# A change to a kernel

A Trainium2 kernel in raw Bass. Each change is traced through the code before it is run; then its result is given, and at the end why.

## The inputs

From the reference program:

~~~python
D_MODEL = 1024
BATCH = 1
SEQ = 1024
DEPTH = 1
GRID_W = 64
CTX_LEN = 256
D_SSD = D_MODEL
SSD_HEADDIM = 64
SSD_HEADS = D_SSD // SSD_HEADDIM
SSD_GROUPS = 4
SSD_HEADS_PER_GROUP = SSD_HEADS // SSD_GROUPS
SSD_STATE = 128
CONV_W = 5
CHUNK = 128
CONV_DIM = D_SSD + 2 * SSD_GROUPS * SSD_STATE
D_FOURIER = D_MODEL // 2
FOURIER_GROUPS = 4
FOURIER_CH = D_FOURIER // FOURIER_GROUPS
D_MIX = D_SSD + D_FOURIER
D_PROJ = D_SSD + CONV_DIM + 2 * SSD_HEADS + D_FOURIER
N_EXPERT_GROUPS = 4
EXPERTS_PER_GROUP = 8
N_EXPERTS = N_EXPERT_GROUPS * EXPERTS_PER_GROUP
TOP_K_INNER = 2
D_EXPERT = D_MODEL // 2
EXPERT_BLOCK = 128
EPS = 1e-6
SSM_WIDTH = D_MODEL // 2
SSM_GROUP_CH = 16
SSM_GROUPS = SSM_WIDTH // SSM_GROUP_CH
SSM_STATE = 64
SGU_WIDTH = D_MODEL // 2
SGU_HEADS = 8
SGU_HEAD_DIM = SGU_WIDTH // SGU_HEADS
SGU_CHUNK = 128
IN_WIDTH = SSM_WIDTH + 2 * SGU_WIDTH
N_GROUPS = 4
N_EXPERTS_2 = N_GROUPS * EXPERTS_PER_GROUP
TOP_K = 2
D_FF_EXPERT = D_MODEL // 2
def setup_inputs(seed=0):
    out = dict(first_inputs(seed))
    for name, value in second_inputs(seed + 1).items():
        if name != "x":
            out[name + "_2"] = value
    return out
def setup_inputs(seed=0):
    import zlib
    import numpy as np
    out = dict(_drawn_inputs(seed))
    spreads = {}
    factors = {}
    for name, (base, spread) in spreads.items():
        noise = np.random.default_rng([zlib.crc32(name.encode()), seed]).standard_normal(out[name].shape)
        drawn = base * np.exp(spread * noise) if base else spread * noise
        out[name] = jnp.asarray(drawn.astype(out[name].dtype))
    for name, factor in factors.items():
        out[name] = (out[name] * factor).astype(out[name].dtype)
    return out
~~~

## The kernel

This version passes the check below. Parts that the changes do not touch are left out, as marked.

~~~python
import math
from contextlib import ExitStack
import concourse.bass as bass
from concourse import mybir
P = 128
D = 1024
SEQ = 1024
T = SEQ // P
J = D // P
N_EXPERTS = 32
SB = 64
PAIR = P + SB
NPAIR = 32
EPS = 1e-6
# ... lines 15 to 21 stand in the diff
I32 = mybir.dt.int32
# ... lines 23 to 26 left out
def bc(ap, n, axis):
    wide = ap.unsqueeze(axis)
# ... lines 29 to 31 left out
def moe_phase(nc, tag, x_in, mod, norm_w, w_rg, b_rg, w_re, b_re, w_gate, w_up, w_down, yrows, pool_dma, keep):
    xr_dram = nc.dram_tensor(f"{tag}_xr", (SEQ, D), F32, kind="Internal").ap()
    blk_dram = nc.dram_tensor(f"{tag}_blk", (1, 4 * NPAIR), I32, kind="Internal").ap()
    x_t = x_in.rearrange("(t p) d -> t p d", p=P)
    xr_t = xr_dram.rearrange("(t p) d -> t p d", p=P)
    NE, NG = w_gate.shape[0], w_re.shape[0]
# ... lines 38 to 44 stand in the diff
            return ctx.enter_context(nc.sbuf_tensor(f"{tag}_{name}", shape, dt))
        def sem(name):
            return ctx.enter_context(nc.semaphore(f"{tag}_{name}"))
        def kept(name, shape, dt=F32):
            return keep.enter_context(nc.sbuf_tensor(f"{tag}_{name}", shape, dt))
        X, ident = kept("X", [P, T, D]), kept("ident", [P, P])
        gate1, gate2, ss, rstd = (kept(n, [P, T]) for n in ("gate1", "gate2", "ss", "rstd"))
        pos1, pos2 = kept("pos1", [P, T], I32), kept("pos2", [P, T], I32)
        NB = NPAIR + 2
        NHI = NB * PAIR // SB
        WF = J // 2 * NF
        idx_a, idx_b, out_a, out_b = (sb(n, [P, NB], I32) for n in ("idxa", "idxb", "outa", "outb"))
# ... lines 57 to 70 stand in the diff
            def sb2(name, shape, dt=F32):
                return c2.enter_context(nc.sbuf_tensor(f"{tag}_{name}", shape, dt))
            def ps2(name, shape, dt=F32):
                return c2.enter_context(nc.psum_tensor(f"{tag}_{name}", shape, dt))
# ... lines 75 to 85 left out
            SU = sb2("SU", [P, P])
            ones = sb2("ones", [P, P])
            iota_e = sb2("iota_e", [P, NE])
            iota_p = sb2("iota_p", [P, 1])
            tokf = sb2("tokf", [P, T])
            iota_s = sb2("iota_s", [P, NHI])
# ... lines 92 to 120 left out
            half, npair, over, gain = (sb2(n, [P, 1]) for n in ("half", "npair", "over", "gain"))
# ... lines 122 to 124 left out
            posf = sb2("posf", [P, T])
# ... lines 126 to 132 stand in the diff
            ps_l = ps2("ps_l", [P, T, 64])
# ... lines 134 to 139 stand in the diff
            s_sh = sem("sh")
# ... lines 141 to 146 left out
            s_xs = sem("xs")
# ... lines 148 to 153 left out
            s_M = sem("M")
# ... lines 155 to 161 stand in the diff
                @block.sync
                def _(sp):
                    for t in range(T):
                        sp.dma_start(X[:, t, :], x_t[t]).then_inc(s_x[t], 16)
                        if t == 0:
                            sp.dma_start(srow[:, :], mod[4 * D:5 * D].partition_broadcast(P)).then_inc(s_par, 16)
                            sp.dma_start(nrow[:, :], norm_w.partition_broadcast(P)).then_inc(s_par, 16)
                        if t == 1:
                            sp.dma_start(shrow[:, :], mod[3 * D:4 * D].partition_broadcast(P)).then_inc(s_sh, 16)
# ... lines 171 to 174 left out
                    sp.dma_start(br[:, NG:NG + NE], b_re.rearrange("g e -> (g e)").partition_broadcast(P)).then_inc(s_br, 16)
# ... lines 176 to 184 stand in the diff
                def _(pool):
                    nc.gpsimd.iota(iota_e[:, :], [[1, NE]], base=0, channel_multiplier=0,
                                   allow_small_or_imprecise_dtypes=True).then_inc(s_const, 1)
                    nc.gpsimd.iota(iota_p[:, :], [[0, 1]], base=0, channel_multiplier=1,
# ... lines 189 to 197 left out
                    nc.gpsimd.memset(ones[:, :], 1.0).then_inc(s_const, 1)
                    pool.wait_ge(s_const, 7)
                    nc.gpsimd.affine_select(out=SU[:, :], in_=ones[:, :], compare_op=ALU.is_gt, fill=0.0, base=0,
                                            pattern=[[1, P]], channel_multiplier=-1).then_inc(s_const, 1)
                    nc.gpsimd.affine_select(out=ident[:, :], in_=ones[:, :], compare_op=ALU.is_equal, fill=0.0,
                                            base=0, pattern=[[1, P]], channel_multiplier=-1).then_inc(s_const, 1)
# ... lines 204 to 214 stand in the diff
                                                 bounds_check=SEQ - 1, oob_is_err=False).then_inc(s_xb[0], 16)
                    nc.gpsimd.indirect_dma_start(x_b[:, :], None, xr_half,
                                                 bass.IndirectOffsetOnAxis(ap=idx_b[:, 0:1], axis=0),
                                                 bounds_check=2 * SEQ - 1, oob_is_err=False).then_inc(s_xb[1], 16)
# ... lines 219 to 250 left out
                def _(pe):
# ... lines 252 to 287 left out
                    pe.wait_ge(s_step, 2)
                    busy(12)
                    pe.wait_ge(s_step, 3)
                    busy(24)
                    for k in range(2):
                        b = [dict(start=(k == 0 and t == 0), stop=(k == 1 and t == T - 1)) for t in range(T)]
                        pe.wait_ge(s_pos, k + 1)
                        for t in range(T):
                            blocks = oh[:, k, t, :].rearrange("p (i c) -> p c i", c=3)
# ... lines 297 to 302 stand in the diff
                    def link(ins):
                        n[0] += 1
                        ins.then_inc(s_d, 1)
                        v.wait_ge(s_d, n[0])
# ... lines 307 to 433 left out
                    nc.vector.tensor_scalar(idx_a[:, :], ps_f[:, 0, :], float(PAD), None, ALU.add).then_inc(s_fi, 1)
                    nc.vector.tensor_scalar(idx_b[:, :], ps_f[:, 1, :], 2.0, upper[:, 0:1], ALU.mult, ALU.add).then_inc(s_fi, 1)
# ... lines 436 to 438 left out
                    link(nc.vector.tensor_reduce(idf[:, 3:4], early[:, :], AX.X, ALU.add))
                    link(nc.vector.tensor_tensor(isbig[:, :], iota_p[:, :], n_big, ALU.is_lt))
                    link(nc.vector.tensor_tensor(idf[:, 0:1], idf[:, 0:1], idf[:, 3:4], ALU.subtract))
                    link(nc.vector.scalar_tensor_tensor(out=idf[:, 0:1], in0=idf[:, 0:1], scalar=isbig[:, 0:1], in1=idf[:, 3:4],
                                                        op0=ALU.mult, op1=ALU.add))
# ... lines 444 to 455 stand in the diff
    blk_dram = nc.dram_tensor(f"{tag}_blk", (1, 4 * NPAIR), I32, kind="Internal").ap()
    out_t = x_out.rearrange("(t p) d -> t p d", p=P)
    xr_t = xr_dram.rearrange("(t p) d -> t p d", p=P)
    NE, NG = w_gate.shape[0], w_re.shape[0]
# ... lines 460 to 466 stand in the diff
            return ctx.enter_context(nc.sbuf_tensor(f"{tag}_{name}", shape, dt))
        def sem(name):
            return ctx.enter_context(nc.semaphore(f"{tag}_{name}"))
        X = sb("X", [P, T, D])
        ident = sb("ident", [P, P])
        NB = NPAIR + 2
        NHI = NB * PAIR // SB
        gate1, gate2, ss, rstd = (sb(n, [P, T]) for n in ("gate1", "gate2", "ss", "rstd"))
        pos1, pos2 = sb("pos1", [P, T], I32), sb("pos2", [P, T], I32)
        idx_a, idx_b, out_a, out_b = (sb(n, [P, NB], I32) for n in ("idxa", "idxb", "outa", "outb"))
        WF = J // 2 * NF
        RXS = 4
        alloc, programs = mix
        with ExitStack() as products_only:
            mixed, mixed_bytes = alloc(products_only, tag)
# ... lines 482 to 495 stand in the diff
            size = [4 * (D + D // 2 + 12 * WF)]
            def sb2(name, shape, dt=F32):
                size[0] += 4 * math.prod(shape[1:])
                return c2.enter_context(nc.sbuf_tensor(f"{tag}_{name}", shape, dt))
            def ps2(name, shape, dt=F32):
                return c2.enter_context(nc.psum_tensor(f"{tag}_{name}", shape, dt))
# ... lines 502 to 506 left out
            nbig, nsml, thr, bend, send, bst, sst, sbase, bbase, early = (
# ... lines 508 to 514 stand in the diff
            xs = sb2("xs", [P, RXS, D])
# ... lines 516 to 521 left out
            SU, ones = sb2("SU", [P, P]), sb2("ones", [P, P])
            iota_e, iota_p = sb2("iota_e", [P, NE]), sb2("iota_p", [P, 1])
            tokf, iota_s = sb2("tokf", [P, T]), sb2("iota_s", [P, NHI])
            at_a, at_b = sb2("at_a", [P, NB]), sb2("at_b", [P, NB])
# ... lines 526 to 531 left out
            acc = ps2("acc", [P, 2, D])
            ps_t = ps2("ps_t", [P, J, P])
# ... lines 534 to 544 stand in the diff
                nc, tag, c2, sem, mixed, xs, X, acc, s_mm, s_y, s_x)
            with nc.Block() as block:
                @block.sync
                def _(sp):
                    mix_load(sp)
                    sp.dma_start(srow[:, :], mod[4 * D:5 * D].partition_broadcast(P)).then_inc(s_par, 16)
                    sp.dma_start(nrow, norm_w.partition_broadcast(P)).then_inc(s_par, 16)
                    sp.dma_start(shrow[:, :], mod[3 * D:4 * D].partition_broadcast(P)).then_inc(s_sh, 16)
# ... lines 553 to 559 left out
                    mix_residual(sp, T - 1)
# ... lines 561 to 575 stand in the diff
                def _(pool):
                    nc.gpsimd.iota(iota_e[:, :], [[1, NE]], base=0, channel_multiplier=0,
                                   allow_small_or_imprecise_dtypes=True).then_inc(s_const, 1)
                    nc.gpsimd.iota(iota_p[:, :], [[0, 1]], base=0, channel_multiplier=1,
# ... lines 580 to 588 left out
                    nc.gpsimd.memset(ones[:, :], 1.0).then_inc(s_const, 1)
                    pool.wait_ge(s_const, 7)
                    nc.gpsimd.affine_select(out=SU[:, :], in_=ones[:, :], compare_op=ALU.is_gt, fill=0.0, base=0,
                                            pattern=[[1, P]], channel_multiplier=-1).then_inc(s_const, 1)
                    nc.gpsimd.affine_select(out=ident[:, :], in_=ones[:, :], compare_op=ALU.is_equal, fill=0.0,
                                            base=0, pattern=[[1, P]], channel_multiplier=-1).then_inc(s_const, 1)
# ... lines 595 to 606 stand in the diff
                                                 bounds_check=SEQ - 1, oob_is_err=False).then_inc(s_xb[0], 16)
                    nc.gpsimd.indirect_dma_start(x_b[:, :], None, xr_half,
                                                 bass.IndirectOffsetOnAxis(ap=idx_b[:, 0:1], axis=0),
                                                 bounds_check=2 * SEQ - 1, oob_is_err=False).then_inc(s_xb[1], 16)
# ... lines 611 to 638 left out
                def _(pe):
# ... lines 640 to 642 left out
                    def turn(u):
# ... lines 644 to 682 left out
                    pe.wait_ge(s_step, 1)
                    busy(12)
                    pe.wait_ge(s_step, 2)
                    busy(24)
                    for k in range(2):
                        b = [dict(start=(k == 0 and t == 0), stop=(k == 1 and t == T - 1)) for t in range(T)]
                        pe.wait_ge(s_pos, k + 1)
                        for t in range(T):
                            blocks = oh[:, k, t, :].rearrange("p (i c) -> p c i", c=3)
# ... lines 692 to 697 stand in the diff
                    def link(ins):
                        n[0] += 1
                        ins.then_inc(s_d, 1)
                        v.wait_ge(s_d, n[0])
# ... lines 702 to 832 left out
                    nc.vector.tensor_scalar(idx_a[:, :], ps_f[:, 0, :], float(PAD), None, ALU.add).then_inc(s_fi, 1)
                    nc.vector.tensor_scalar(idx_b[:, :], ps_f[:, 1, :], 2.0, upper[:, 0:1], ALU.mult, ALU.add).then_inc(s_fi, 1)
# ... lines 835 to 838 left out
                    link(nc.vector.tensor_tensor(isbig[:, :], iota_p[:, :], n_big, ALU.is_lt))
                    link(nc.vector.tensor_tensor(idf[:, 0:1], idf[:, 0:1], idf[:, 3:4], ALU.subtract))
                    link(nc.vector.scalar_tensor_tensor(out=idf[:, 0:1], in0=idf[:, 0:1], scalar=isbig[:, 0:1], in1=idf[:, 3:4],
                                                        op0=ALU.mult, op1=ALU.add))
# ... lines 843 to 854 stand in the diff
    def alloc(to, tag):
        wh, wl = (to.enter_context(nc.sbuf_tensor(f"{tag}_{n}", [P, K, D], F32R)) for n in ("wh", "wl"))
        mh, ml = (to.enter_context(nc.sbuf_tensor(f"{tag}_{n}", [P, K, SEQ], F32R)) for n in ("mh", "ml"))
        grow = to.enter_context(nc.sbuf_tensor(f"{tag}_grow", [P, D], F32))
        return (wh, wl, mh, ml, grow), 4 * (2 * K * D + 2 * K * SEQ + D)
    def programs(nc, tag, ctx, sem, mixed, ring, X, acc, s_mm, s_y, s_x):
# ... lines 861 to 885 left out
        def step(t, k):
# ... lines 887 to 893 left out
        def first(pe):
# ... lines 895 to 916 left out
def moe_tail(nc, tag, sem, X, x_a, ident, ss, rstd, gate1, gate2, pos1, pos2, yrows, s_ga, final_w, out_t):
    NF = D // 2
    with ExitStack() as c2:
        def sb2(name, shape, dt=F32):
            return c2.enter_context(nc.sbuf_tensor(f"{tag}_{name}", shape, dt))
# ... lines 922 to 927 left out
        acc = c2.enter_context(nc.psum_tensor(f"{tag}_cacc", [P, 4, D], F32))
        s_mm = sem("cmm")
        s_row = sem("row")
# ... lines 931 to 938 left out
        with nc.Block() as block:
# ... lines 940 to 951 left out
                def link(ins):
                    n[0] += 1
                    ins.then_inc(s_v, 1)
                    v.wait_ge(s_v, n[0])
# ... lines 956 to 997 left out
            def _(sp):
                sp.dma_start(frow[:, :], final_w.partition_broadcast(P)).then_inc(s_row, 16)
                for t in range(T):
# ... lines 1001 to 1007 stand in the diff
    assert WF == JF // 2 * D and D == 2 * NF
    with ExitStack() as ctx:
        def sb(name, shape, dt=F32):
            return ctx.enter_context(nc.sbuf_tensor(f"{tag}_{name}", shape, dt))
        def ps(name, shape):
            return ctx.enter_context(nc.psum_tensor(f"{tag}_{name}", shape, F32))
# ... lines 1014 to 1019 stand in the diff
        hT_ah, hT_al = sb("hTah", [P, JF, P], F32R), sb("hTal", [P, JF, P], F32R)
        ring_h, ring_l = sb("ringh", [P, 2, WF], F32R), sb("ringl", [P, 2, WF], F32R)
        y_a, y_b = sb("yra", [P, D]), sb("yrb", [P, NF])
        g2a, g2b = sb("g2a", [P, D]), sb("g2b", [P, NF])
        ps_x = ps("ps_x", [P, J, P])
        ps_ga, ps_ua = ps("ps_ga", [P, NF]), ps("ps_ua", [P, NF])
        ps_b = ps("ps_b", [P, 2, HF])
# ... lines 1027 to 1033 stand in the diff
        s_wh, s_wl, s_ring, s_xTh, s_hTl = (sem(k) for k in ("wh", "wl", "ring", "xTh", "hTl"))
        s_ya, s_yb, s_one, s_g2 = (sem(k) for k in ("yca", "ycb", "one", "g2"))
        y_half = yrows.rearrange("s (h d) -> (s h) d", h=2)
        def pairs(eng):
            return eng.value_load(blk_dram[0:1, 2:3], min_val=2, max_val=NPAIR)
        with nc.Block() as block:
            @block.sync
            def _(sp):
                n = pairs(sp)
# ... lines 1043 to 1075 stand in the diff
                def scatter(i, idx, row, dst, y, s_y, r, rows):
                    pool.wait_ge(s_y, i + 2)
                    pool.sem_inc(s_one, 1)
                    nc.gpsimd.tensor_copy(row[:, :], idx[:, bass.ds(i, 1)]).then_inc(s_to[r], 1)
                    pool.wait_ge(s_to[r], i + 1)
# ... lines 1081 to 1096 stand in the diff
                def rows_a(turn):
                    pe.wait_ge(s_xb[0], 16 * turn + 16)
                    pe.wait_ge(s_xTb, turn)
                    for j in range(J):
                        last = nc.tensor.transpose(ps_x[:, j, :], x_a[:, j::J], ident[:, :])
                    last.then_inc(s_xta, 1)
                def rows_b(turn):
                    pe.wait_ge(s_xb[1], 16 * turn + 16)
                    pe.sem_inc(s_one, 1)
# ... lines 1106 to 1162 left out
                with pe.Fori(0, n) as i:
# ... lines 1164 to 1188 left out
                        down_b(i, h)
# ... lines 1190 to 1196 stand in the diff
                act.sem_inc(s_sila, 1)
                def high(p, h):
                    nc.scalar.activation(ring_h[:, h, :], w_a[p][:, h * WF:(h + 1) * WF], ACT.Copy).then_inc(s_wh, 1)
# ... lines 1200 to 1205 stand in the diff
                        act.wait_ge(s_ring, 6 * i + h + 1)
# ... lines 1207 to 1209 left out
                    act.wait_ge(s_wa[2], 16 * i + 16)
# ... lines 1211 to 1216 left out
                    act.wait_ge(s_wa[0], 16 * i + 32)
                    act.wait_ge(s_ring, 6 * i + 5)
                    high(0, 0)
                    act.wait_ge(s_ring, 6 * i + 6)
# ... lines 1221 to 1227 stand in the diff
                    v.wait_ge(s_xt, turn + 2)
                    nc.vector.tensor_copy(xT[:, :, :], ps).then_inc(s_xT, 1)
                def wide_T(turn):
                    v.wait_ge(s_xta, turn + 2)
                    nc.vector.tensor_copy(xT_ah[:, :, :], ps_x[:, :, :]).then_inc(s_xTh, 1)
                    v.wait_ge(s_xTh, turn + 1)
                    nc.vector.tensor_tensor(xT_al[:, :, :], ps_x[:, :, :], xT_ah[:, :, :].bitcast(F32), ALU.subtract).then_inc(s_xTa, 1)
                def low(p, h, q):
# ... lines 1236 to 1246 stand in the diff
                    low(2, 0, 6 * i + 4)
# ... lines 1248 to 1259 left out
                    wide_T(i + 1)
# ... lines 1261 to 1271 stand in the diff
class Chain:
# ... lines 1273 to 1279 left out
def mod_phase(nc, rows, w, b, out):
# ... lines 1281 to 1283 left out
    with ExitStack() as ctx:
        cs = ctx.enter_context(nc.sbuf_tensor("mod_c", [P, n_r, J], F32))
        sg = ctx.enter_context(nc.sbuf_tensor("mod_s", [P, n_r, J], F32))
        row = ctx.enter_context(nc.sbuf_tensor("mod_r", [P, G3, 512], F32))
        ring = ctx.enter_context(nc.sbuf_tensor("mod_ring", [P, R, NQ4, 512], F32))
        acc = ctx.enter_context(nc.psum_tensor("mod_acc", [P, G3, 512], F32))
        s_w = [ctx.enter_context(nc.semaphore(f"mod_w{r}")) for r in range(R)]
        s_c, s_b, s_silu, s_mm, s_row, s_out = (ctx.enter_context(nc.semaphore(f"mod_{k}"))
# ... lines 1292 to 1333 left out
def mod_tiles(nc, ctx, parts, acc):
# ... lines 1335 to 1340 left out
    row = ctx.enter_context(nc.sbuf_tensor("mt_row", [P, NG, 512], F32))
    ring = ctx.enter_context(nc.sbuf_tensor("mt_ring", [P, R, NQ4, 512], F32))
    s_w = [ctx.enter_context(nc.semaphore(f"mt_w{r}")) for r in range(R)]
    s_c, s_b, s_mm, s_row, s_out = (ctx.enter_context(nc.semaphore(f"mt_{k}"))
# ... lines 1345 to 1395 left out
    src, w, b, out = part
    R, NA, MC = ring.shape[1], macc.shape[1], ring.shape[2]
    n_c, n = w.shape[1] // MC, MC // NQ4
    s_w = [ctx.enter_context(nc.semaphore(f"{tag}_w{r}")) for r in range(R)]
# ... lines 1400 to 1468 left out
    order = [(0, 0), (1, 0), (0, 1), (0, 2), (1, 1), (1, 2)]
# ... lines 1470 to 1476 left out
        def sb(name, shape, dt_=F32):
            return ctx.enter_context(nc.sbuf_tensor(f"xp_{name}", shape, dt_))
        def sem(name):
            return ctx.enter_context(nc.semaphore(f"xp_{name}"))
# ... lines 1481 to 1484 left out
        rows = sb("rows", [NROW, P])
# ... lines 1486 to 1498 left out
        first = [min(J * NMC, s) for s in (0, 5, 10, 15, 20, 24, 28, 32)]
# ... lines 1500 to 1514 left out
        acc = ctx.enter_context(nc.psum_tensor("xp_acc", [P, 4, 512], F32))
# ... lines 1516 to 1518 left out
        s_to = [sem(f"to{r}") for r in range(4)]
        s_o = [sem(f"o{r}") for r in range(RO)]
        s_one, s_mask, s_cin, s_ct, s_cw, s_par, s_col, s_din = (
            sem(k) for k in ("one", "mask", "cin", "ct", "cw", "par", "col", "din"))
        s_sq, s_var, s_sd, s_rstd, s_xs, s_tr, s_nev, s_th, s_tl = (
            sem(k) for k in ("sq", "var", "sd", "rstd", "xs", "tr", "nev", "th", "tl"))
# ... lines 1525 to 1554 left out
                def weights(n):
                    c0, nc_ = columns(n)
                    if n >= 2:
                        sp.wait_ge(s_lo, n - 1)
                    sp.dma_start(raw[:, n % 2, :, 0:nc_], w_v[:, :, c0:c0 + nc_]).then_inc(s_raw[n % 2], 16)
# ... lines 1560 to 1922 left out
        def sb(name, shape):
            return ctx.enter_context(nc.sbuf_tensor(f"ss_{name}", shape, F32))
        def ps(name, shape):
            return ctx.enter_context(nc.psum_tensor(f"ss_{name}", shape, F32))
        def sem(name):
            return ctx.enter_context(nc.semaphore(f"ss_{name}"))
# ... lines 1929 to 2171 left out
    C, NB = G * P, 2
    CB = C // NB
    with ExitStack() as ctx:
        def sb(name, shape):
            return ctx.enter_context(nc.sbuf_tensor(f"fo_{name}", shape, F32))
        def ps(name, shape):
            return ctx.enter_context(nc.psum_tensor(f"fo_{name}", shape, F32))
        def sem(name):
            return ctx.enter_context(nc.semaphore(f"fo_{name}"))
# ... lines 2181 to 2193 left out
        s_in, s_rt, s_w, s_cw, s_u, s_ev, s_v, s_g, s_o, s_oe, s_ol = (
            sem(k) for k in ("in", "rt", "w", "cw", "u", "ev", "v", "g", "o", "oe", "ol"))
# ... lines 2196 to 2311 left out
        for u, (src, _, _) in enumerate(units):
# ... lines 2313 to 2329 left out
        def sb(name, shape, dt_=F32):
            return ctx.enter_context(nc.sbuf_tensor(f"{tag}_{name}", shape, dt_))
        def sem(name):
            return ctx.enter_context(nc.semaphore(f"{tag}_{name}"))
# ... lines 2334 to 2338 left out
        acc = ctx.enter_context(nc.psum_tensor(f"{tag}_acc", [P, TH, D], F32))
# ... lines 2340 to 2471 left out
        ident = top.enter_context(nc.sbuf_tensor("x1_ident", [P, P], F32))
# ... lines 2473 to 2475 left out
            def sb(name, shape):
                return mid.enter_context(nc.sbuf_tensor(f"x1_{name}", shape, F32))
# ... lines 2478 to 2521 left out
        acc = ctx.enter_context(nc.psum_tensor("mg_acc", [P, 4, 2, 512], F32))
# ... lines 2523 to 2586 left out
    X, ident, gate1, gate2, ss1, rstd1, pos1, pos2, s_ga = combine
    NF = D // 2
    U0, A0, G0 = M2, 2 * M2, 3 * M2
    L0 = G0 + 2 * D // P
    NCH, NB = L0 + M2, G0 + 2
# ... lines 2592 to 2597 left out
    order = [(0, 0), (1, 0), (0, 1), (1, 1)] + [(n, g) for n in range(2, NCH) for g in range(2)]
# ... lines 2599 to 2611 left out
        def sb(name, shape, dt_=F32, to=ctx):
            return to.enter_context(nc.sbuf_tensor(f"xq_{name}", shape, dt_))
        def sem(name):
            return ctx.enter_context(nc.semaphore(f"xq_{name}"))
# ... lines 2616 to 2627 left out
        acc = ctx.enter_context(nc.psum_tensor("xq_acc", [P, 4, 512], F32))
# ... lines 2629 to 2636 left out
        def weights(sp, n):
            if n >= 2:
                sp.wait_ge(s_lo, n - 1)
            sp.dma_start(raw[:, n % 2, 0:rows_of(n), :], source(n)).then_inc(s_raw[n % 2], 16)
# ... lines 2641 to 3413 left out
        pool_dma = [ctx.enter_context(nc.semaphore(f"pool_dma{k}")) for k in range(2 * POOL_DMA_SEMAPHORES)]
# ... lines 3415 to 3417 left out
    yrows = nc.dram_tensor("yrows", (NPAIR * PAIR, D), F32, kind="Internal").ap()
# ... lines 3419 to 3455 left out
~~~

## The check

Each version is built for the chip and then run in the instruction-level simulator with its race detector on. The run must end, and the outputs must be finite and agree with the reference within bounds. A version can fail by a data race, a semaphore race, a deadlock, NaN or inf, wrong values, a read of memory that it has not written, or a refusal by the build. The simulator fills memory that was never written with NaN and refuses most reads of bytes that still belong to an earlier tile.

## Change 1, to the kernel above

~~~diff
--- before.py
+++ after.py
@@ -15,7 +15,7 @@
 NEG = -1e30
 ROUND = 1.5 * 2.0 ** 23
 TINY = 1e-37
-POOL_DMA_SEMAPHORES = 8
+POOL_DMA_SEMAPHORES = 11
 PAD = 4 * SEQ
 F32 = mybir.dt.float32
 F32R = mybir.dt.float32r
@@ -38,7 +38,7 @@
     EG = NE // NG
     NF = w_gate.shape[2]
     JF = NF // P
-    s_xb, s_ga, s_ys = pool_dma[0:2], pool_dma[2:6], pool_dma[6:8]
+    s_xb, s_ga, s_ys, s_wa = pool_dma[0:2], pool_dma[2:6], pool_dma[6:8], pool_dma[8:11]
     xr_half = xr_dram.rearrange("s (h d) -> (s h) d", h=2)
     with ExitStack() as ctx:
         def sb(name, shape, dt=F32):
@@ -57,14 +57,12 @@
         x_a, x_b = sb("xa", [P, D]), sb("xb", [P, D // 2])
         w_a = [sb(f"wa{p}", [P, 2 * WF]) for p in range(3)]
         w_b = [sb(f"wb{p}", [P, WF]) for p in range(6)]
-        s_wa = [sem(f"wa{p}") for p in range(3)]
+        idx_w, first = sb("idxw", [P, NB], I32), sb("first", [P, 1], I32)
         s_wb = [sem(f"wb{p}") for p in range(6)]
-        ga_dram, ua_dram = (w.rearrange("e (p j) f -> e p (j f)", j=J) for w in (w_gate, w_up))
+        wide = [w.rearrange("e (p j) f -> (e p) (j f)", j=J) for w in (w_gate, w_up)]
+        wide.append(w_down.rearrange("e (p c) d -> (e p) (c d)", c=JF))
         gb_dram, ub_dram = (w.rearrange("e (h p j) f -> e h p (j f)", h=2, j=J // 2) for w in (w_gate, w_up))
-        da_dram = w_down.rearrange("e (p c) d -> e p (c d)", c=JF)
         db_dram = w_down.rearrange("e (h p c) d -> e h p (c d)", h=2, c=2)
-        def piece_a(e, p):
-            return (ga_dram, ua_dram, da_dram)[p][e]
         def piece_b(e, p):
             return (gb_dram, ub_dram)[p // 2][e][p % 2] if p < 4 else db_dram[e][p - 4]
         with ExitStack() as c2:
@@ -126,7 +124,8 @@
             early = sb2("early", [P, NE])
             later = sb2("later", [P, 1])
             isbig, upper, back = (sb2(n, [P, 1]) for n in ("isbig", "upper", "back"))
-            at_a, at_b, pad_a, pad_b = (sb2(n, [P, NB]) for n in ("at_a", "at_b", "pad_a", "pad_b"))
+            at_a, at_b, pad_a, pad_b, spread, weight, again = (
+                sb2(n, [P, NB]) for n in ("at_a", "at_b", "pad_a", "pad_b", "spread", "weight", "again"))
             idf = sb2("idf", [P, 4])
             ids = sb2("ids", [P, 4], I32)
             ps_t = ps2("ps_t", [P, 2, J, P])
@@ -134,6 +133,7 @@
             ps_q = ps2("ps_q", [P, 2, 512])
             ps_r, ps_c = (ps_q[:, 0, h * T * NE:(h + 1) * T * NE].rearrange("p (t e) -> p t e", e=NE) for h in range(2))
             ps_f = ps_q[:, 1, 0:2 * NB].rearrange("p (c i) -> p c i", c=2)
+            ps_e = ps_q[:, 0, 0:NB]
             s_x = [sem(f"x{i}") for i in range(T)]
             s_par = sem("par")
             s_wr, s_br, s_wrc = sem("wr"), sem("br"), sem("wrc")
@@ -155,7 +155,7 @@
             s_rank = sem("rank")
             s_pos = sem("pos")
             s_blk = sem("blk")
-            s_ft, s_fi, s_step, s_zero = sem("ft"), sem("fi"), sem("step"), sem("zero")
+            s_ft, s_fi, s_step, s_zero, s_spread, s_we = (sem(k) for k in ("ft", "fi", "step", "zero", "spread", "we"))
             s_st = sem("st")
             s_sr = [sem(f"sr{r}") for r in range(RXS)]
             with nc.Block() as block:
@@ -176,9 +176,8 @@
                     for t in range(T):
                         sp.wait_ge(s_xs, t + 1)
                         sp.dma_start(xr_t[t], xs[:, t % RXS, :]).then_inc(s_sr[t % RXS], 16)
-                    for w, s_w, ps in ((w_a, s_wa, (0, 1)), (w_b, s_wb, range(4)), (w_a, s_wa, (2,)), (w_b, s_wb, (4, 5))):
-                        for p in ps:
-                            sp.dma_start(w[p][:, :], piece_a(0, p) if w is w_a else piece_b(1, p)).then_inc(s_w[p], 16)
+                    for p in range(6):
+                        sp.dma_start(w_b[p][:, :], piece_b(1, p)).then_inc(s_wb[p], 16)
                     for r in range(RXS):
                         sp.wait_ge(s_sr[r], 16 * (T // RXS))
                 @block.gpsimd
@@ -204,11 +203,17 @@
                     pool.wait_ge(s_wr, 32)
                     nc.gpsimd.tensor_copy(wr[:, :, 0:NG], wrg[:, :, :]).then_inc(s_wrc, 1)
                     nc.gpsimd.tensor_copy(wr[:, :, NG:NG + NE].rearrange("p j (g e) -> p g j e", g=NG), wre[:, :, :, :]).then_inc(s_wrc, 1)
+                    nc.gpsimd.iota(first[:, :], [[0, 1]], base=0, channel_multiplier=1).then_inc(s_zero, 1)
+                    pool.wait_ge(s_xs, T)
+                    pool.wait_ge(s_zero, 1)
+                    for p in range(3):
+                        nc.gpsimd.indirect_dma_start(w_a[p][:, :], None, wide[p],
+                                                     bass.IndirectOffsetOnAxis(ap=first[:, 0:1], axis=0)).then_inc(s_wa[p], 16)
                     nc.gpsimd.memset(x_a[:, :], 0.0).then_inc(s_zero, 1)
                     nc.gpsimd.memset(x_b[:, :], 0.0).then_inc(s_zero, 1)
                     for r in range(RXS):
                         pool.wait_ge(s_sr[r], 16 * (T // RXS))
-                    pool.wait_ge(s_zero, 2)
+                    pool.wait_ge(s_zero, 3)
                     pool.wait_ge(s_fi, 2)
                     nc.gpsimd.indirect_dma_start(x_a[:, :], None, xr_dram,
                                                  bass.IndirectOffsetOnAxis(ap=idx_a[:, 0:1], axis=0),
@@ -297,6 +302,8 @@
                             nc.tensor.matmul(ps_f[0:SB, :, :], ol[:, k, t, :], blocks[:, 0:3:2, :], **b[t])
                             last = nc.tensor.matmul(ps_f[SB:P, :, :], ol[:, k, t, :], blocks[:, 1:3, :], **b[t])
                     last.then_inc(s_ft, 1)
+                    pe.wait_ge(s_spread, 1)
+                    nc.tensor.matmul(ps_e, ones[:, :], spread[:, :], start=True, stop=True).then_inc(s_we, 1)
                 @block.vector
                 def _(v):
                     n = [0]
@@ -444,12 +451,20 @@
                     link(nc.vector.tensor_scalar(idf[:, 0:2], idf[:, 0:2], float(NE - 1), None, ALU.min))
                     link(nc.vector.tensor_copy(idf[:, 2:3], npair[:, :]))
                     nc.vector.tensor_copy(ids[:, :], idf[:, :]).then_inc(s_blk, 1)
+                    nc.vector.tensor_scalar(spread[:, :], ident[:, 0:NB], idf[:, 0:1], None, ALU.mult).then_inc(s_spread, 1)
                     nc.vector.tensor_scalar(pad_a[:, :], ps_f[:, 0, :], -0.5, 8.0 * NPAIR * PAIR, ALU.is_gt, ALU.mult)
                     link(nc.vector.tensor_scalar(pad_b[:, :], ps_f[:, 1, :], -0.5, 8.0 * NPAIR * PAIR, ALU.is_gt, ALU.mult))
                     link(nc.vector.tensor_tensor(out_a[:, :], pad_a[:, :], at_a[:, :], ALU.add))
                     link(nc.vector.scalar_tensor_tensor(out=out_b[:, :], in0=pad_b[:, :], scalar=back[:, 0:1], in1=at_b[:, :],
                                                         op0=ALU.add, op1=ALU.add))
-        expert_pairs(nc, tag, w_a, w_b, s_wa, s_wb, piece_a, piece_b, NE, NF, xr_dram, xr_half, blk_dram, yrows, ident, s_xb, s_ys, sem, idx_a, idx_b, out_a, out_b, x_a, x_b, mod[5 * D:6 * D])
+                    v.wait_ge(s_we, 1)
+                    link(nc.vector.tensor_scalar(weight[:, :], ps_e, float(P), iota_p[:, 0:1], ALU.mult, ALU.add))
+                    link(nc.vector.tensor_tensor(again[:, 1:NB], weight[:, 1:NB], weight[:, 0:NB - 1], ALU.is_equal))
+                    link(nc.vector.scalar_tensor_tensor(out=again[:, 1:NB], in0=iota_s[:, 1:NB], scalar=npair[:, 0:1],
+                                                        in1=again[:, 1:NB], op0=ALU.is_ge, op1=ALU.add))
+                    link(nc.vector.scalar_tensor_tensor(out=idx_w[:, 1:NB], in0=again[:, 1:NB], scalar=8.0 * NE * P,
+                                                        in1=weight[:, 1:NB], op0=ALU.mult, op1=ALU.add))
+        expert_pairs(nc, tag, w_a, w_b, s_wa, s_wb, wide, idx_w, piece_b, NE, NF, xr_dram, xr_half, blk_dram, yrows, ident, s_xb, s_ys, sem, idx_a, idx_b, out_a, out_b, x_a, x_b, mod[5 * D:6 * D])
     return X, ident, gate1, gate2, ss, rstd, pos1, pos2, s_ga
 def mixed_moe(nc, tag, mix, mod, norm_w, w_rg, b_rg, w_re, b_re, w_gate, w_up, w_down, final_w, x_out, yrows, pool_dma):
     xr_dram = nc.dram_tensor(f"{tag}_xr", (SEQ, D), F32, kind="Internal").ap()
@@ -460,7 +475,7 @@
     EG = NE // NG
     NF = w_gate.shape[2]
     JF = NF // P
-    s_xb, s_ga, s_ys = pool_dma[0:2], pool_dma[2:6], pool_dma[6:8]
+    s_xb, s_ga, s_ys, s_wa = pool_dma[0:2], pool_dma[2:6], pool_dma[6:8], pool_dma[8:11]
     xr_half = xr_dram.rearrange("s (h d) -> (s h) d", h=2)
     with ExitStack() as ctx:
         def sb(name, shape, dt=F32):
@@ -482,14 +497,12 @@
         x_a, x_b = sb("xa", [P, D]), sb("xb", [P, D // 2])
         w_a = [sb(f"wa{p}", [P, 2 * WF]) for p in range(3)]
         w_b = [sb(f"wb{p}", [P, WF]) for p in range(6)]
-        s_wa = [sem(f"wa{p}") for p in range(3)]
+        idx_w, first = sb("idxw", [P, NB], I32), sb("first", [P, 1], I32)
         s_wb = [sem(f"wb{p}") for p in range(6)]
-        ga_dram, ua_dram = (w.rearrange("e (p j) f -> e p (j f)", j=J) for w in (w_gate, w_up))
+        wide = [w.rearrange("e (p j) f -> (e p) (j f)", j=J) for w in (w_gate, w_up)]
+        wide.append(w_down.rearrange("e (p c) d -> (e p) (c d)", c=JF))
         gb_dram, ub_dram = (w.rearrange("e (h p j) f -> e h p (j f)", h=2, j=J // 2) for w in (w_gate, w_up))
-        da_dram = w_down.rearrange("e (p c) d -> e p (c d)", c=JF)
         db_dram = w_down.rearrange("e (h p c) d -> e h p (c d)", h=2, c=2)
-        def piece_a(e, p):
-            return (ga_dram, ua_dram, da_dram)[p][e]
         def piece_b(e, p):
             return (gb_dram, ub_dram)[p // 2][e][p % 2] if p < 4 else db_dram[e][p - 4]
         with ExitStack() as c2:
@@ -508,7 +521,7 @@
                 sb2(n, [P, NE]) for n in ("nbig", "nsml", "thr", "bend", "send", "bst", "sst", "sbase", "bbase", "early"))
             half, npair, over, gain, later, isbig, upper, back = (
                 sb2(n, [P, 1]) for n in ("half", "npair", "over", "gain", "later", "isbig", "upper", "back"))
-            pad_a, pad_b = sb2("pad_a", [P, NB]), sb2("pad_b", [P, NB])
+            pad_a, pad_b, spread, weight, again = (sb2(n, [P, NB]) for n in ("pad_a", "pad_b", "spread", "weight", "again"))
             idf, ids = sb2("idf", [P, 4]), sb2("ids", [P, 4], I32)
             if mixed_bytes > size[0]:
                 sb2("pad", [P, (mixed_bytes - size[0]) // 4])
@@ -534,11 +547,13 @@
             ps_l = ps2("ps_l", [P, 2, 512])
             ps_n, ps_r = acc[:, 0, 0:NE], acc[:, 0, 512:512 + T * NE].rearrange("p (t e) -> p t e", e=NE)
             ps_f = acc[:, 1, 0:2 * NB].rearrange("p (c i) -> p c i", c=2)
+            ps_e = acc[:, 0, 0:NB]
             s_x = [sem(f"x{i}") for i in range(T)]
             s_par, s_sh, s_wr, s_br, s_wrc, s_const = (sem(k) for k in ("par", "sh", "wr", "br", "wrc", "const"))
             s_mm, s_y, s_sq, s_var, s_rstd, s_sqrt, s_xm, s_xs = (sem(k) for k in ("mm", "y", "sq", "var", "rstd", "sqrt", "xm", "xs"))
             s_tr, s_xT, s_log, s_lr, s_d, s_dg, s_eg, s_M, s_rank = (sem(k) for k in ("tr", "xT", "log", "lr", "dchain", "dg", "eg", "M", "rank"))
             s_pos, s_blk, s_ft, s_fi, s_step, s_st, s_zero = (sem(k) for k in ("pos", "blk", "ft", "fi", "step", "st", "zero"))
+            s_spread, s_we = sem("spread"), sem("we")
             s_sr = [sem(f"sr{r}") for r in range(RXS)]
             LAST = T - 1
             mix_load, mix_residual, mix_high, mix_low, mix_first, mix_tile, mix_evict, K, shares = programs(
@@ -561,15 +576,13 @@
                     def row_store(t):
                         sp.wait_ge(s_xs, t + 1)
                         sp.dma_start(xr_t[t], xs[:, t % RXS, :]).then_inc(s_sr[t % RXS], 16)
-                    order = [(w, s_w, p) for w, s_w, ps in ((w_a, s_wa, (0, 1)), (w_b, s_wb, range(4)),
-                                                            (w_a, s_wa, (2,)), (w_b, s_wb, (4, 5))) for p in ps]
                     for t in range(T - 1):
                         row_store(t)
                     sp.wait_ge(s_mm, LAST)
-                    for n, (w, s_w, p) in enumerate(order):
-                        if n == 1:
+                    for p in range(6):
+                        if p == 1:
                             row_store(T - 1)
-                        sp.dma_start(w[p][:, :], piece_a(0, p) if w is w_a else piece_b(1, p)).then_inc(s_w[p], 16)
+                        sp.dma_start(w_b[p][:, :], piece_b(1, p)).then_inc(s_wb[p], 16)
                     for r in range(RXS):
                         sp.wait_ge(s_sr[r], 16 * (T // RXS))
                 @block.gpsimd
@@ -595,12 +608,17 @@
                     pool.wait_ge(s_wr, 32)
                     nc.gpsimd.tensor_copy(wr[:, :, 0:NG], wrg[:, :, :]).then_inc(s_wrc, 1)
                     nc.gpsimd.tensor_copy(wr[:, :, NG:NG + NE].rearrange("p j (g e) -> p g j e", g=NG), wre[:, :, :, :]).then_inc(s_wrc, 1)
+                    nc.gpsimd.iota(first[:, :], [[0, 1]], base=0, channel_multiplier=1).then_inc(s_zero, 1)
                     pool.wait_ge(s_mm, LAST)
+                    pool.wait_ge(s_zero, 1)
+                    for p in range(3):
+                        nc.gpsimd.indirect_dma_start(w_a[p][:, :], None, wide[p],
+                                                     bass.IndirectOffsetOnAxis(ap=first[:, 0:1], axis=0)).then_inc(s_wa[p], 16)
                     nc.gpsimd.memset(x_a[:, :], 0.0).then_inc(s_zero, 1)
                     nc.gpsimd.memset(x_b[:, :], 0.0).then_inc(s_zero, 1)
                     for r in range(RXS):
                         pool.wait_ge(s_sr[r], 16 * (T // RXS))
-                    pool.wait_ge(s_zero, 2)
+                    pool.wait_ge(s_zero, 3)
                     pool.wait_ge(s_fi, 2)
                     nc.gpsimd.indirect_dma_start(x_a[:, :], None, xr_dram,
                                                  bass.IndirectOffsetOnAxis(ap=idx_a[:, 0:1], axis=0),
@@ -692,6 +710,8 @@
                             nc.tensor.matmul(ps_f[0:SB, :, :], ol[:, k, t, :], blocks[:, 0:3:2, :], **b[t])
                             last = nc.tensor.matmul(ps_f[SB:P, :, :], ol[:, k, t, :], blocks[:, 1:3, :], **b[t])
                     last.then_inc(s_ft, 1)
+                    pe.wait_ge(s_spread, 1)
+                    nc.tensor.matmul(ps_e, ones[:, :], spread[:, :], start=True, stop=True).then_inc(s_we, 1)
                 @block.vector
                 def _(v):
                     n = [0]
@@ -843,12 +863,20 @@
                     link(nc.vector.tensor_scalar(idf[:, 0:2], idf[:, 0:2], float(NE - 1), None, ALU.min))
                     link(nc.vector.tensor_copy(idf[:, 2:3], npair[:, :]))
                     nc.vector.tensor_copy(ids[:, :], idf[:, :]).then_inc(s_blk, 1)
+                    nc.vector.tensor_scalar(spread[:, :], ident[:, 0:NB], idf[:, 0:1], None, ALU.mult).then_inc(s_spread, 1)
                     nc.vector.tensor_scalar(pad_a[:, :], ps_f[:, 0, :], -0.5, 8.0 * NPAIR * PAIR, ALU.is_gt, ALU.mult)
                     link(nc.vector.tensor_scalar(pad_b[:, :], ps_f[:, 1, :], -0.5, 8.0 * NPAIR * PAIR, ALU.is_gt, ALU.mult))
                     link(nc.vector.tensor_tensor(out_a[:, :], pad_a[:, :], at_a[:, :], ALU.add))
                     link(nc.vector.scalar_tensor_tensor(out=out_b[:, :], in0=pad_b[:, :], scalar=back[:, 0:1], in1=at_b[:, :],
                                                         op0=ALU.add, op1=ALU.add))
-        expert_pairs(nc, tag, w_a, w_b, s_wa, s_wb, piece_a, piece_b, NE, NF, xr_dram, xr_half, blk_dram, yrows, ident, s_xb, s_ys, sem, idx_a, idx_b, out_a, out_b, x_a, x_b, mod[5 * D:6 * D])
+                    v.wait_ge(s_we, 1)
+                    link(nc.vector.tensor_scalar(weight[:, :], ps_e, float(P), iota_p[:, 0:1], ALU.mult, ALU.add))
+                    link(nc.vector.tensor_tensor(again[:, 1:NB], weight[:, 1:NB], weight[:, 0:NB - 1], ALU.is_equal))
+                    link(nc.vector.scalar_tensor_tensor(out=again[:, 1:NB], in0=iota_s[:, 1:NB], scalar=npair[:, 0:1],
+                                                        in1=again[:, 1:NB], op0=ALU.is_ge, op1=ALU.add))
+                    link(nc.vector.scalar_tensor_tensor(out=idx_w[:, 1:NB], in0=again[:, 1:NB], scalar=8.0 * NE * P,
+                                                        in1=weight[:, 1:NB], op0=ALU.mult, op1=ALU.add))
+        expert_pairs(nc, tag, w_a, w_b, s_wa, s_wb, wide, idx_w, piece_b, NE, NF, xr_dram, xr_half, blk_dram, yrows, ident, s_xb, s_ys, sem, idx_a, idx_b, out_a, out_b, x_a, x_b, mod[5 * D:6 * D])
         moe_tail(nc, tag, sem, X, x_a, ident, ss, rstd, gate1, gate2, pos1, pos2, yrows, s_ga, final_w, out_t)
 def mixed_output(nc, m_dram, w_v, x_rows, gate):
     K, R = D // P, 4
@@ -1001,7 +1029,7 @@
                     sp.wait_ge(s_f, t + 1)
                     sp.dma_start(out_t[t], X[:, t, :]).then_inc(s_out, 16)
                 sp.wait_ge(s_out, 16 * T)
-def expert_pairs(nc, tag, w_a, w_b, s_wa, s_wb, piece_a, piece_b, NE, NF, xr_dram, xr_half, blk_dram, yrows, ident, s_xb, s_ys, sem, idx_a, idx_b, out_a, out_b, x_a, x_b, g2):
+def expert_pairs(nc, tag, w_a, w_b, s_wa, s_wb, wide, idx_w, piece_b, NE, NF, xr_dram, xr_half, blk_dram, yrows, ident, s_xb, s_ys, sem, idx_a, idx_b, out_a, out_b, x_a, x_b, g2):
     JF = NF // P
     HF = NF // 2
     WF = J // 2 * NF
@@ -1014,6 +1042,7 @@
         xT_ah, xT_al = sb("xTah", [P, J, P], F32R), sb("xTal", [P, J, P], F32R)
         xT_b = sb("xTb", [P, J // 2, P])
         row_a, row_b, to_a, to_b = (sb(n, [P, 1], I32) for n in ("rowa", "rowb", "toa", "tob"))
+        row_w = [sb(f"roww{p}", [P, 1], I32) for p in range(3)]
         sil_a, sil_b = sb("sila", [P, NF]), sb("silb", [P, HF])
         hid_a, hid_b = sb("hida", [P, NF]), sb("hidb", [P, HF])
         hT_b = sb("hTb", [P, JF // 2, P])
@@ -1027,7 +1056,8 @@
         ps_h = ps("ps_h", [P, JF, P])
         ps_y = ps("ps_y", [P, D])
         s_used = sem("used")
-        s_row, s_to, s_free = ([sem(f"{k}{r}") for r in range(2)] for k in ("row", "to", "free"))
+        s_row, s_to = ([sem(f"{k}{r}") for r in range(2)] for k in ("row", "to"))
+        s_rw, s_clear = [sem(f"roww{p}") for p in range(3)], sem("clear")
         s_xta, s_xtb, s_xTa, s_xTb = (sem(k) for k in ("xta", "xtb", "xTa", "xTb"))
         s_sila, s_silb, s_hida, s_hidb = (sem(k) for k in ("sila", "silb", "hida", "hidb"))
         s_hta, s_htb, s_hTa, s_hTb = (sem(k) for k in ("hta", "htb", "hTa", "hTb"))
@@ -1043,33 +1073,23 @@
                 sp.sem_inc(s_used, 6)
                 sp.sem_inc(s_wl, 6)
                 with sp.Fori(1, n) as i:
-                    e_a = sp.value_load(blk_dram[0:1, bass.ds(4 * i, 1)], min_val=0, max_val=NE - 1)
-                    for p in range(2):
-                        sp.wait_ge(s_wl, 6 * i + 2 * p + 2)
-                        sp.dma_start(w_a[p][:, :], piece_a(e_a, p)).then_inc(s_wa[p], 16)
                     e_b = sp.value_load(blk_dram[0:1, bass.ds(4 * i + 1, 1)], min_val=0, max_val=NE - 1)
                     for p in range(4):
                         sp.wait_ge(s_used, 6 * i + p + 1)
                         sp.dma_start(w_b[p][:, :], piece_b(e_b, p)).then_inc(s_wb[p], 16)
-                    sp.wait_ge(s_wl, 6 * i + 6)
-                    sp.dma_start(w_a[2][:, :], piece_a(e_a, 2)).then_inc(s_wa[2], 16)
                     for p in (4, 5):
                         sp.wait_ge(s_used, 6 * i + p + 1)
                         sp.dma_start(w_b[p][:, :], piece_b(e_b, p)).then_inc(s_wb[p], 16)
-                sp.wait_ge(s_wa[0], 16 * n)
-                sp.sem_inc(s_wa[0], 16)
             @block.gpsimd
             def _(pool):
                 n = pairs(pool)
                 for s in (s_xta, s_xtb):
                     pool.sem_inc(s, 1)
-                for s in s_free:
-                    pool.sem_inc(s, 1)
-                def gather(i, idx, row, src, x, s_xt, r, rows):
-                    pool.wait_ge(s_xt, i + 2)
+                def gather(turn, wait, idx, row, src, x, s_xt, r, rows):
+                    pool.wait_ge(s_xt, wait + 1)
                     pool.sem_inc(s_one, 1)
-                    nc.gpsimd.tensor_copy(row[:, :], idx[:, bass.ds(i + 1, 1)]).then_inc(s_row[r], 1)
-                    pool.wait_ge(s_row[r], i + 1)
+                    nc.gpsimd.tensor_copy(row[:, :], idx[:, bass.ds(turn, 1)]).then_inc(s_row[r], 1)
+                    pool.wait_ge(s_row[r], wait)
                     pool.sem_inc(s_one, 1)
                     pool.indirect_dma_start(x[:, :], None, src, bass.IndirectOffsetOnAxis(ap=row[:, :], axis=0),
                                             bounds_check=rows - 1, oob_is_err=False).then_inc(s_xb[r], 16)
@@ -1081,16 +1101,35 @@
                     pool.sem_inc(s_one, 1)
                     pool.indirect_dma_start(dst, bass.IndirectOffsetOnAxis(ap=row[:, :], axis=0), y[:, :], None,
                                             bounds_check=rows - 1, oob_is_err=False).then_inc(s_ys[r], 16)
+                def weights(i, p):
+                    pool.wait_ge(s_wl, 6 * i + 2 * p + 8)
+                    pool.sem_inc(s_one, 1)
+                    nc.gpsimd.tensor_copy(row_w[p][:, :], idx_w[:, bass.ds(i + 1, 1)]).then_inc(s_rw[p], 1)
+                    pool.wait_ge(s_rw[p], i + 1)
+                    pool.sem_inc(s_one, 1)
+                    pool.indirect_dma_start(w_a[p][:, :], None, wide[p], bass.IndirectOffsetOnAxis(ap=row_w[p][:, :], axis=0),
+                                            bounds_check=NE * P - 1, oob_is_err=False).then_inc(s_wa[p], 16)
+                nc.gpsimd.memset(y_a[:, :], 0.0).then_inc(s_clear, 1)
+                nc.gpsimd.memset(y_b[:, :], 0.0).then_inc(s_clear, 1)
+                pool.wait_ge(s_clear, 2)
+                pool.indirect_dma_start(yrows, bass.IndirectOffsetOnAxis(ap=out_a[:, NPAIR + 1:], axis=0), y_a[:, :], None,
+                                        bounds_check=NPAIR * PAIR - 1, oob_is_err=False).then_inc(s_ys[0], 16)
+                pool.indirect_dma_start(y_half, bass.IndirectOffsetOnAxis(ap=out_b[:, NPAIR + 1:], axis=0), y_b[:, :], None,
+                                        bounds_check=2 * NPAIR * PAIR - 1, oob_is_err=False).then_inc(s_ys[1], 16)
+                gather(1, 1, idx_a, row_a, xr_dram, x_a, s_xta, 0, SEQ)
                 with pool.Fori(0, n) as i:
-                    gather(i, idx_a, row_a, xr_dram, x_a, s_xta, 0, SEQ)
+                    gather(i + 1, i + 1, idx_b, row_b, xr_half, x_b, s_xtb, 1, 2 * SEQ)
+                    for p in range(3):
+                        weights(i, p)
+                    gather(i + 2, i + 2, idx_a, row_a, xr_dram, x_a, s_xta, 0, SEQ)
                     scatter(i, out_a, to_a, yrows, y_a, s_ya, 0, NPAIR * PAIR)
                     scatter(i, out_b, to_b, y_half, y_b, s_yb, 1, 2 * NPAIR * PAIR)
-                    gather(i, idx_b, row_b, xr_half, x_b, s_xtb, 1, 2 * SEQ)
-                    for r in range(2):
-                        pool.wait_ge(s_ys[r], 16 * i + 16)
-                        pool.sem_inc(s_free[r], 1)
-                for r in range(2):
-                    pool.wait_ge(s_xb[r], 16 * n + 16)
+                pool.wait_ge(s_xb[0], 16 * n + 32)
+                pool.sem_inc(s_one, 1)
+                pool.wait_ge(s_xb[1], 16 * n + 16)
+                pool.sem_inc(s_one, 1)
+                for s in (*s_ys, *s_wa):
+                    pool.wait_ge(s, 16 * n + 16)
                     pool.sem_inc(s_one, 1)
             @block.tensor
             def _(pe):
@@ -1190,7 +1229,6 @@
                     rows_b(i + 1)
             @block.scalar
             def _(act):
-                n = pairs(act)
                 act.dma_start(g2a[:, :], g2.partition_broadcast(P)).then_inc(s_g2, 16)
                 for d in range(2):
                     act.dma_start(g2b[d * SB:(d + 1) * SB, :], g2[d * NF:(d + 1) * NF].partition_broadcast(SB)).then_inc(s_g2, 16)
@@ -1200,6 +1238,7 @@
                 act.wait_ge(s_wa[0], 16)
                 for h in range(2):
                     high(0, h)
+                n = pairs(act)
                 with act.Fori(0, n) as i:
                     act.wait_ge(s_wa[1], 16 * i + 16)
                     for h in range(2):
@@ -1221,7 +1260,6 @@
                     high(0, 1)
             @block.vector
             def _(v):
-                n = pairs(v)
                 for s in (s_hida, s_hidb, s_hta, s_htb, s_hTb, s_ya, s_yb):
                     v.sem_inc(s, 1)
                 def rows_T(ps, xT, turn, s_xt, s_xT):
@@ -1236,11 +1274,12 @@
                     v.wait_ge(s_wh, q + 1)
                     nc.vector.tensor_tensor(ring_l[:, h, :], w_a[p][:, h * WF:(h + 1) * WF], ring_h[:, h, :].bitcast(F32),
                                             ALU.subtract).then_inc(s_wl, 1)
+                wide_T(0)
                 for h in range(2):
                     low(0, h, h)
-                wide_T(0)
                 rows_T(ps_x[:, 0:J // 2, :], xT_b, 0, s_xtb, s_xTb)
                 v.wait_ge(s_g2, 48)
+                n = pairs(v)
                 with v.Fori(0, n) as i:
                     for h in range(2):
                         low(1, h, 6 * i + h + 2)
@@ -1261,11 +1300,11 @@
                     v.wait_ge(s_htb, i + 2)
                     nc.vector.tensor_copy(hT_b[:, :, :], ps_h[:, 0:2, :]).then_inc(s_hTb, 1)
                     v.wait_ge(s_ring, 6 * i + 6)
-                    v.wait_ge(s_free[0], i + 1)
+                    v.wait_ge(s_ys[0], 16 * i + 16)
                     nc.vector.tensor_tensor(y_a[:, :], ps_y[:, :], g2a[:, :], ALU.mult).then_inc(s_ya, 1)
                     low(0, 0, 6 * i + 6)
                     v.wait_ge(s_used, 6 * i + 12)
-                    v.wait_ge(s_free[1], i + 1)
+                    v.wait_ge(s_ys[1], 16 * i + 16)
                     nc.vector.tensor_tensor(y_b[:, :], ps_b[:, :, :].rearrange("p a f -> p (a f)"), g2b[:, :], ALU.mult).then_inc(s_yb, 1)
                     low(0, 1, 6 * i + 7)
                     rows_T(ps_x[:, 0:J // 2, :], xT_b, i + 1, s_xtb, s_xTb)
~~~

### Trace

1. The hunks in order.
- `POOL_DMA_SEMAPHORES` goes from 8 to 11, and `s_wa` becomes `pool_dma[8:11]` in both phases.
- `idx_w` [P,34] I32 and `first` [P,1] I32 are allocated after `w_b`; `wide` replaces `piece_a`.
- `spread`, `weight`, `again` and `ps_e` are new, with `s_spread` and `s_we`.
- SP no longer loads `w_a`. Pool does it, by an indirect gather through `first`.
- PE gets one ones-matmul into `ps_e`; DVE builds `idx_w`.
- `mixed_moe` takes the same edits, with `ps_e = acc[:, 0, 0:NB]`.
- `expert_pairs` moves the `w_a` loads to Pool (`weights`), prefetches `x_a` one turn further, drops `s_free`, adds a first scatter of zeros, and moves `pairs` on ACT and DVE.

2. Shapes of `wide`. `WF = J//2*NF` = 4·512 = 2048, so `w_a[p]` has 4096 words per partition. A gate row is 8·512 = 4096 words and a down row is 4·1024 = 4096. The e stride is 128 times the p stride, so `(e p)` merges. Row e·128+p is the old `piece_a(e, p)` partition.

3. Values of `idx_w`. `spread` holds idf[k,0] on the diagonal. `ones`ᵀ·`spread` gives every partition the expert of pair i, and `weight` = 128e+p. A repeat, or i ≥ npair, adds 8·32·128 = 32768, above the bound 4095, so the gather leaves `w_a` as it is. Pair 0 is expert 0, as in the removed `piece_a(0, p)`, so a repeat at pair 1 also finds the right weights. The contents of `iota_s` are left out. The loop reads columns 1 to n ≤ 32, inside the written 1..33.

4. PSUM. Does the new matmul meet a reader? `ps_e` lies in bank 0 of `ps_q` (or of `acc`), while DVE then reads `ps_f`, in another bank (`ps_q[:, 1]`, or `acc[:, 1]`, which starts 4 KiB on). The matmul waits for `s_spread`, incremented after the chain that used the ranks and counts. DVE reads `ps_e` after `s_we`. `idf` was finished by a `link` before `spread`. This closes.

5. `s_wa` counts. The initial gather brings 16. `weights(0, 0)` waits for `s_wl` ≥ 8: `sp.sem_inc(s_wl, 6)` plus the two prologue `low` calls. p=1 waits for 10 and p=2 for 12, after their own two lows. A middle trip, i=5, p=0, waits for 38 = 6+2+30. The last trip leaves 16n+16; ACT's `16 * i + 32` at i=n-1 is 16n+16, and the final Pool wait is equal to it. `low` waits for `s_wh`, so the ACT read is finished too, and `row_w[p]` is free because the data it fetched has been consumed.

6. Gathers of x. The prologue `gather(1, 1, …)` waits for `s_xta` ≥ 2, that is the seed plus PE's first transposes of `x_a`. In the loop the `a` gather waits for i+3 and `s_row[0]` ≥ i+2; one prologue copy plus i+1 loop copies make i+2. At i=n-1 it waits for n+2 = 1+(n+1) transposes. It reads column n+1 ≤ 33, inside 34. `s_xb[0]` ends at 16n+32, as waited for. `s_xb[1]` ends at 16n+16.

7. Scatter and the y buffers. The zero scatter uses column 33, a pad column past the last pair; it gives 16. DVE waits for 16i+16 before `y_a` and `y_b`, so scatter i-1 is complete. Can Pool block this? Before scatter i, Pool needs the lows of pieces 1 and 2 and `rows_a(i+1)`. DVE's lows of piece 2 and `wide_T(i+1)` come before its `y_a` write. The last loads needed in the same trip, `weights(i, 0)` and `gather` of b, stand before the scatters. The printed waits show no cycle.

8. `moe_phase`, early gathers. `first` is written by iota; `s_zero` ≥ 1 guards the gather; the memsets bring 3, which is the later wait. `w_a` is live for the phase, and no printed user overlaps it.

9. `mixed_moe`, the same lines. Where does `first` lie? `alloc(products_only, tag)` takes `wh, wl, mh, ml, grow`, and the `with` closes before `x_a` is allocated at the outer indentation. The later allocations therefore reuse those bytes while `mix_load(sp)` and the mix programs use `mixed` inside the block. The code's own accounting says so: `size = [4 * (D + D // 2 + 12 * WF)]` counts `x_a`, `x_b`, `w_a`, `w_b`, and `sb2("pad", …)` fills up to `mixed_bytes` before `xs`, `SU`, `ones` and `iota_e`, the buffers used early.

10. In bytes, with K=8: `wh` 0–32768, `wl` to 65536, `mh` to 98304, `ml` to 131072, `grow` to 135168. The new allocations are 4096+2048+49152+49152 = 104448, then `idx_w` 136 bytes, then `first` near 104584 (rounding moves it by some bytes). That is 6280 bytes into `ml`: word 1570, k=1, column 546, in token tile 4. `first` therefore shares bytes with the low half of the mixer operand.

11. Is the write of `first` ordered after the mix products? The Pool order is `pool.wait_ge(s_wr, 32)`, two copies, then `nc.gpsimd.iota(first[:, :], …)`, and only then `pool.wait_ge(s_mm, LAST)`. The gate that protects overlaid bytes stands after the iota. `s_wr` counts router-weight loads, needed already for the first tile's logits. The lines that issue them are left out, but nothing printed makes them wait for tile 4's products. PE's read of tile 4 is therefore unordered with the iota.

12. What follows? If the iota lands between the `ml` write and its use, one operand column is damaged. `s_zero` ≥ 1 only proves that the iota completed. Two engines touch the same bytes with no order, and the detector meets this before the gather runs.

13. Do the other new buffers have this fault? `idx_w` is also in the region, but its writes come at the end of DVE's routing chain, after the last tile. The `w_a` gathers come after `s_mm` ≥ LAST, the gate SP used before its own loads. `spread`, `weight` and `again` come late. Only `first` is early.

14. Weighing. The counts in `expert_pairs` close and the index arithmetic agrees. The fault is the iota into `first`, overlaid on `ml` and issued ahead of its `s_mm` wait. A hidden ordering through `s_wr` is the only thing that could save it. The forecast is a data race in `mixed_moe`.

Verdict before the run: it fails with a data race (chance of passing: 13 in 100).

### Result

The version failed with a data race.

~~~text
RaceCondition: Single-core race (core 0)
READ(m2_ml) without proper synchronization with prior op WRITE(m2_first) which is Pool instruction #355, but this READ is only synchronized with Pool instructions through #354.
Prior Instruction I-13477 :  PL Iota out=[dt.int32@m2_first_set:[[1, 128], [1, 1]]] pattern=[[0, 1]] base=0 channel_multiplier=1  update:S[m2_zero]++1
Current Instruction I-13849 :  PE Matmult out=[dt.float32@m2_acc_set:[[2048, 128], [1, 512]]] in=[dt.float32r@m2_wh_set+1024:[[8192, 128], [1, 512]], dt.float32r@m2_ml_set+1536:[[8192, 128], [1, 128]]] start_tensor_calc=False stop_tensor_calc=False tile_size=(128, 128) tile_position=(0, 0) 
~~~

## Trying a fix

Step 11 found it. `WRITE(m2_first)` is Pool instruction #355, I-13477, and `READ(m2_ml)` is PE's matmul I-13849, synchronized with Pool only through #354. In `mixed_moe` the iota must follow `pool.wait_ge(s_mm, LAST)`; `moe_phase` has no such overlay.

~~~diff
--- before.py
+++ after.py
@@ -609,6 +609,6 @@
                     nc.gpsimd.tensor_copy(wr[:, :, 0:NG], wrg[:, :, :]).then_inc(s_wrc, 1)
                     nc.gpsimd.tensor_copy(wr[:, :, NG:NG + NE].rearrange("p j (g e) -> p g j e", g=NG), wre[:, :, :, :]).then_inc(s_wrc, 1)
+                    pool.wait_ge(s_mm, LAST)
                     nc.gpsimd.iota(first[:, :], [[0, 1]], base=0, channel_multiplier=1).then_inc(s_zero, 1)
-                    pool.wait_ge(s_mm, LAST)
                     pool.wait_ge(s_zero, 1)
                     for p in range(3):
~~~

The iota now stands behind the wait that already guarded the `x_a` memset and the `w_b` loads over the same region. `pool.wait_ge(s_zero, 1)` still precedes the gathers, and the count still reaches 3. No bytes or semaphores are added. The remaining risk is a fault hidden behind this one in `m2`, such as bank 0 of `acc` or the values of `iota_s`; since `moe_phase` has the same lines, a pass is likelier. Chance of passing: 84 in 100.

The patched version passed the check.

The run shows that the gate cures the race on `first`; it was not run on a chip. The lines that increment `s_mm` are left out, so that `s_mm` ≥ `LAST` comes after PE's last read of these bytes rests on the pass and not on printed code. The patch cures the overlap in time, since the bytes stay shared, and gives up running the iota beside the products. The forecast is loose on one point: `w_b` is guarded by SP's own `sp.wait_ge(s_mm, LAST)`, not by Pool's wait. Allocating `first` before `alloc, programs = mix` is another place.

## Why change 1 failed

The rule comes from the code: bytes lent first to the mixer products may be rewritten only after PE has read them. In `mixed_moe`, before the change, Pool's memsets of `x_a` and `x_b` and SP's weight loads each stood behind a wait for `s_mm` ≥ `LAST`.

A chip is exposed too: the Trainium skill's architecture overview calls unsynchronised access to one memory a real hazard. An iota that lands between the `ml` write and PE's read damages an operand column (not run).

The trace in hindsight. The trace's forecast of a data race was right, by the reported cause. Steps 9 to 11 decided it. The recounted offset agrees with the message: word 1570 lies in the 128 words read from word 1536. The counts of steps 5 and 6 (38, n+2, 16n+32) also hold.

Step 9 read the closing of `products_only` from printed lines, and the message bears out the overlap. Step 14 left open a hidden ordering through `s_wr`; the message settles that none covers this read. The outcome in step 12 is not run. The patched version supports the closures in steps 4 to 7 under the simulator only.

To carry over. When a small buffer is added beside allocations that reuse a closed scope's bytes, compute its offset and check that its first write stands behind the wait that ends the old use, rather than only the later gathers that use it.
